# A change to a kernel

A Trainium2 kernel in raw Bass. Each change is traced through the code before it is run; then its result is given, and at the end why.

## The inputs

From the reference program:

~~~python
D_MODEL = 1024
BATCH = 1
SEQ = 128
DEPTH = 1
DEC_BATCH = 1
DEC_SEQ = 512
PAST_LEN = 128
GRID_W = 64
N_FOUR_GROUPS = 4
FOUR_GROUP = 128
FOUR_W = N_FOUR_GROUPS * FOUR_GROUP
N_HEADS = 4
HEAD_K = 128
HEAD_V = 128
HGRN_K_W = N_HEADS * HEAD_K
HGRN_V_W = N_HEADS * HEAD_V
D_FF = 2816
CHUNK = 32
N_MOD = 9
EPS = 1e-6
IN_COLS = FOUR_W + 3 * HGRN_K_W + 2 * HGRN_V_W + 2 * D_MODEL
kernel_name = "hybrid_fnet_hgrn2_macaron_diffusion_step"
_drawn_inputs = setup_inputs
def setup_inputs(seed: int = 0) -> dict:
    key = jax.random.key(seed)
    ks = jax.random.split(key, 17)
    n = jax.random.normal
    f32 = jnp.float32
    return {
        "x_prompt": n(ks[0], (BATCH, SEQ, D_MODEL), f32),
        "x_sample": n(ks[1], (DEC_BATCH, DEC_SEQ, D_MODEL), f32),
        "state_hgrn": 0.5 * n(ks[2], (DEC_BATCH, DEPTH, 2, N_HEADS, HEAD_K, HEAD_V), f32),
        "c": n(ks[3], (DEC_BATCH, D_MODEL), f32),
        "c_ctx": n(ks[4], (D_MODEL,), f32),
        "w_mod": 0.5 * D_MODEL ** -0.5 * n(ks[5], (DEPTH, D_MODEL, N_MOD * D_MODEL), f32),
        "b_mod": 0.01 * n(ks[6], (DEPTH, N_MOD * D_MODEL), f32),
        "norm_pre": 1.0 + 0.05 * n(ks[7], (DEPTH, 3, D_MODEL), f32),
        "norm_post": 1.0 + 0.05 * n(ks[8], (DEPTH, 3, D_MODEL), f32),
        "ffn_w_in": D_MODEL ** -0.5 * n(ks[9], (DEPTH, 2, D_MODEL, 2 * D_FF), f32),
        "ffn_w_out": D_FF ** -0.5 * n(ks[10], (DEPTH, 2, D_FF, D_MODEL), f32),
        "w_in": D_MODEL ** -0.5 * n(ks[11], (DEPTH, D_MODEL, IN_COLS), f32),
        "w_four": FOUR_W ** -0.5 * n(ks[12], (DEPTH, FOUR_W, D_MODEL), f32),
        "hgrn_gain": 1.0 + 0.05 * n(ks[13], (DEPTH, HGRN_V_W), f32),
        "w_hgrn": HGRN_V_W ** -0.5 * n(ks[14], (DEPTH, HGRN_V_W, D_MODEL), f32),
        "w_out": D_MODEL ** -0.5 * n(ks[15], (DEPTH, D_MODEL, D_MODEL), f32),
        "lb_logits": 0.5 * n(ks[16], (DEPTH + 1, 2, HGRN_K_W), f32),
    }
def setup_inputs(seed=0):
    import zlib
    import numpy as np
    out = dict(_drawn_inputs(seed))
    spreads = {}
    factors = {'state_hgrn': 8.0, 'norm_post': 3.451, 'hgrn_gain': 6.248}
    for name, (base, spread) in spreads.items():
        noise = np.random.default_rng([zlib.crc32(name.encode()), seed]).standard_normal(out[name].shape)
        drawn = base * np.exp(spread * noise) if base else spread * noise
        out[name] = __import__('jax').numpy.asarray(drawn.astype(out[name].dtype))
    for name, factor in factors.items():
        out[name] = (out[name] * factor).astype(out[name].dtype)
    return out
~~~

## The kernel

This version passes the check below. Parts that the changes do not touch are left out, as marked.

~~~python
import concourse.bass as bass
from concourse import mybir
P = 128
D = 1024
KT = D // P
CTX, LAT = 128, 512
T = CTX + LAT
HALF = T // 2
QT = T // 4
NCH = T // P
DFF = 2816
FT = DFF // P
NH = 4
NMOD = 9
EPS = 1e-6
TB = T * 4
W_IN_GATES = 3072
fp32 = mybir.dt.float32
fp32r = mybir.dt.float32r
u8 = mybir.dt.uint8
ACT = mybir.ActivationFunctionType
ALU = mybir.AluOpType
PHASES = [
    ("ffn0_in", FT, [1, 1]),
    ("ffn0_out", KT // 2, [1] * 6),
    ("mix_heads", NH // 2, [1] * 10),
    ("mix_u", NH // 2, [1, 1]),
    ("mix_merge", KT // 2, [1, 1, 2, 1, 1, 2]),
    ("mix_out", KT // 2, [1, 1]),
    ("ffn1_in", FT, [1, 1]),
    ("ffn1_out", KT // 2, [1] * 6),
]
MOD_EARLY = 4
MOD_LATE = NMOD * D // 512 - MOD_EARLY
MOD_AFTER = (3, 5, 6, 7)
MOD_LATE_FREE = MOD_LATE
HEAD_COLS = [512, 1024, 1536, 2048, 2560]
KEYS = [(0, 0), (0, 1), (0, 2), (0, 3), (1, 0), (1, 2), (1, 3), (1, 4)]
OUT_SPLIT = [(0, 8), (8, 7), (15, 7)]
class Phase:
    def __init__(self, slabs, dmas, bodies, kinds):
        self.base, self.raw0, self.bodies, self.kinds = slabs, list(dmas), bodies, kinds
        self.per = len(kinds)
        self.raw_per = [16 * sum(k for n, k in enumerate(kinds) if n % 2 == s) for s in (0, 1)]
    def slab(self, body, pos):
        return body * self.per + (self.base + pos)
    def raw_need(self, body, pos):
        body, pos = body + pos // self.per, pos % self.per
        s = pos % 2
        within = 16 * sum(k for n, k in enumerate(self.kinds[:pos + 1]) if n % 2 == s)
        return body * self.raw_per[s] + (self.raw0[s] + within)
def plan():
    out, slabs, dmas = {}, 0, [0, 0]
    for name, bodies, kinds in PHASES:
        ph = Phase(slabs, dmas, bodies, kinds)
        out[name] = ph
        slabs += bodies * ph.per
        dmas = [dmas[s] + bodies * ph.raw_per[s] for s in (0, 1)]
    return out, slabs
def hybrid_step_kernel(nc, x_prompt, x_sample, state_hgrn, c, c_ctx, w_mod, b_mod, norm_pre, norm_post,
                       ffn_w_in, ffn_w_out, w_in, w_four, hgrn_gain, w_hgrn, w_out, lb_logits,
                       t_const, t_dft, t_mask, y_prompt, y_sample, new_state):
    PLAN, NSLAB = plan()
    top = [(nc.sbuf_base + 31) // 32 * 32]
    def place(name, shape, dtype, at=None):
        size = mybir.dt.size(dtype)
        for n in shape[1:]:
            size *= n
        if at is None:
            at = top[0]
            top[0] = (at + size + 31) // 32 * 32
        return nc.alloc_sbuf_tensor_at(name, shape, dtype, offset=at)
    XT = place("XT", [P, KT, T], fp32)
# ... lines 74 to 76 left out
    Y = place("Y", [P, KT, T], fp32, at=h_at)
    mid_at = top[0]
    Mhi = place("Mhi", [P, FT, T], fp32r)
    Mlo = place("Mlo", [P, FT, T], fp32r)
    raw = [place(f"raw{s}", [P, KT, P], fp32) for s in (0, 1)]
    Whi = [place(f"Whi{s}", [P, KT, P], fp32r) for s in (0, 1)]
    Wlo = [place(f"Wlo{s}", [P, KT, P], fp32r) for s in (0, 1)]
    TT = [place(f"TT{s}", [P, T], fp32) for s in (0, 1, 2)]
    ident = place("ident", [P, P + 32], fp32)
    ones_d = place("ones_d", [P, P], fp32)
    SEL = place("SEL", [P, 4, P], fp32)
    RQ = place("RQ", [P, QT], fp32)
    VA = place("VA", [P, 120], fp32)
    VB = place("VB", [P, 36], fp32)
    MV = place("MV", [P, NMOD * KT, 2], fp32)
    Avec = place("Avec", [P, 3, KT, 2], fp32)
    Gvec = place("Gvec", [P, 3, KT, 2], fp32)
    LB = place("LB", [P, 5, 8], fp32)
    mask = place("mask", [P, 7, P], u8)
    assert top[0] <= nc.sbuf_usable_end, (top[0], nc.sbuf_usable_end)
    def tile_at(n):
        return mid_at + n * TB
# ... lines 99 to 103 left out
    modw = [place(f"modw{s}", [P, KT, 512], fp32, at=tile_at(11) + 16384 * s) for s in range(4)]
# ... lines 105 to 107 left out
    SW = [place(f"SW{s}", [P, KT, 32], fp32, at=late_at[1] + 16384 + 1024 * s) for s in (0, 1)]
    S2 = place("S2", [P, KT, 62], fp32, at=late_at[1] + 16384 + 2048)
    BT = [place(f"BT{s}", [P, T], fp32, at=tile_at(n)) for s, n in enumerate((37, 38, 39, 40, 41, 42))]
    BH = BT[3:6]
    OUTB = place("OUTB", [P, NCH, D], fp32, at=tile_at(0))
    Yhi = place("Yhi", [P, NH, T], fp32r, at=tile_at(0))
    Ylo = place("Ylo", [P, NH, T], fp32r, at=tile_at(4))
    UT = [place(f"UT{g}", [P, NCH, P], fp32, at=tile_at(18 + 4 * g)) for g in range(NH)]
    VRI = [place(f"VRI{g}", [P, 2, T], fp32, at=tile_at(n)) for g, n in enumerate((32, 34, 37, 40))]
    DFTS = place("DFTS", [P, 512], fp32, at=tile_at(36))
    DFTL = [[place(f"DFTL{part}{a}", [P, 512], fp32, at=tile_at(16 + 8 * part + 4 * (a // 2) + a % 2))
             for a in range(4)] for part in range(2)]
    QD = place("QD", [P, 2, NH, T], fp32, at=tile_at(8))
    KD = place("KD", [P, 2, NH, T], fp32, at=tile_at(16))
    FD = place("FD", [P, 2, NH, T], fp32, at=tile_at(24))
    VT = place("VT", [P, NCH, 512], fp32, at=tile_at(32))
    GT = place("GT", [P, NH, T], fp32, at=tile_at(36))
    AT = place("AT", [P, T], fp32, at=tile_at(0))
    KX = [place(f"KX{n}", [P, T], fp32, at=tile_at(1 + n)) for n in range(2)]
    OSQ = place("OSQ", [P, T], fp32, at=tile_at(3))
    OT = place("OT", [P, T], fp32, at=tile_at(7))
    maskf = place("maskf", [P, 7, P], fp32, at=tile_at(4))
    KTOK = place("KTOK", [P, 8, P], fp32, at=tile_at(40))
    SV = place("SV", [P, 2, 4, P], fp32, at=tile_at(40) + 4096)
    SO = place("SO", [P, 2, P], fp32, at=tile_at(40) + 8192)
# ... lines 133 to 136 left out
    PP = [nc.alloc_psum_tensor(f"PP{n}", [P, 2, 512], fp32) for n in range(4)]
    def halves(n):
        return PP[n][:, :, 0:HALF]
    def flat(n):
        return PP[n][:, :, :].rearrange("p a b -> p (a b)")
    def two(ap):
        return ap.rearrange("p (a b) -> p a b", a=2)
    sems = {}
    def sem(name):
        if name not in sems:
            sems[name] = nc.alloc_semaphore(name)
        return sems[name]
    raw_full = [sem("raw_full0"), sem("raw_full1")]
    hi_done, lo_done = sem("hi_done"), sem("lo_done")
    slab_done = sem("slab_done")
    TOK = [(0, 0, CTX), (1, CTX, T)]
    def level_ap(tensor, hd, first, tokens, h):
        base = tensor[:, 0, hd, first:first + tokens]
        return bass.AP(base.tensor, base.offset,
                       [[2 * NH * T, P], [2 * h, tokens // (2 * h)], [NH * T + h, 2], [1, h]])
    POOL_TILES = (0, 2, 4, 5)
    def x_new_need(b, n):
        if n in POOL_TILES:
            return sem("x_new_pool"), b * len(POOL_TILES) + POOL_TILES.index(n) + 1
        others = [m for m in range(KT) if m not in POOL_TILES]
        return sem("x_new_dve"), b * len(others) + others.index(n) + 1
    def pair_of(hd, lev):
        return 2 + (hd + lev) % 2
# ... lines 165 to 167 left out
    def _(sp):
# ... lines 169 to 179 left out
        for i in range(4):
            sp.dma_start(modw[i][:, :, :], wm[:, :, i * 512:(i + 1) * 512]).then_inc(sem(f"modw_in{i}"), 16)
        def load(ph, body, pos, parts, first=False):
            if not first:
                sp.wait_ge(lo_done, ph.slab(body, pos) - 1)
            for k0, kn, src in parts:
                sp.dma_start(raw[pos % 2][:, k0:k0 + kn, :], src).then_inc(raw_full[pos % 2], 16)
        def col(ap, start):
            return ap[:, :, bass.ds(start, P)]
        def ffn_in_pair(ph, w, j, first=False):
            load(ph, j, 0, [(0, KT, col(w, j * P))], first)
            load(ph, j, 1, [(0, KT, col(w, j * P + DFF))], first)
        def load_mod(i, s):
            sp.dma_start(modl[s][:, :, :], wm[:, :, bass.ds(i * 512, 512)]).then_inc(sem(f"modl_in{s}"), 16)
        def load_ffn_in(f):
            ph = PLAN[f"ffn{f}_in"]
            w = ffn_w_in[0, f].rearrange("(k p) n -> p k n", p=P)
            if f == 0:
                ffn_in_pair(ph, w, 0, first=True)
                sp.wait_ge(sem("mod_mm"), MOD_EARLY)
                sp.wait_ge(sem("h_ready"), KT)
                load_mod(MOD_EARLY, 0)
                load_mod(MOD_EARLY + 1, 1)
                with sp.Fori(0, MOD_LATE // 2 - 1) as jj:
                    for s in range(2):
                        ffn_in_pair(ph, w, jj * 2 + (1 + s))
                        sp.wait_ge(sem("mod_mm"), jj * 2 + (MOD_EARLY + s + 1))
                        load_mod(jj * 2 + (MOD_EARLY + 2 + s), s)
                with sp.Fori(MOD_LATE - 1, FT) as j:
# ... lines 209 to 212 left out
        def load_ffn_out(f):
            ph = PLAN[f"ffn{f}_out"]
            w = ffn_w_out[0, f].rearrange("(k p) n -> p k n", p=P)
            with sp.Fori(0, ph.bodies) as j:
                for n2 in range(2):
                    for s, (k0, kn) in enumerate(OUT_SPLIT):
                        load(ph, j, 3 * n2 + s, [(0, kn, w[:, k0:k0 + kn, bass.ds(j * 2 * P + n2 * P, P)])])
# ... lines 220 to 222 left out
        ph = PLAN["mix_heads"]
# ... lines 224 to 227 left out
        ph = PLAN["mix_u"]
# ... lines 229 to 231 left out
        ph = PLAN["mix_merge"]
# ... lines 233 to 240 left out
        ph = PLAN["mix_out"]
# ... lines 242 to 255 left out
    def _(pool):
        def split_lo(first, count):
            with pool.Fori(0, count // 2) as j:
                for s in range(2):
                    pool.wait_ge(hi_done, j * 2 + (first + s + 1))
                    nc.gpsimd.tensor_tensor(Wlo[s][:, :, :], raw[s][:, :, :], Whi[s][:, :, :].bitcast(fp32),
                                            ALU.subtract).then_inc(lo_done, 1)
        def boundary(b):
            for n in POOL_TILES:
                pool.wait_ge(sem("y_scaled"), b * KT + n + 1)
                nc.gpsimd.tensor_tensor(XT[:, n, :], XT[:, n, :], BT[n % 6][:, :], ALU.add)\
                    .then_inc(sem("x_new_pool"), 1)
        first = 0
        for b, name in enumerate(("mix_heads", "ffn1_in", None)):
            until = PLAN[name].base + 2 if name else NSLAB
            split_lo(first, until - first)
            boundary(b)
            first = until
    @block.tensor
    def _(pe):
        mm = nc.tensor.matmul
        def slab(ph, body, pos, rhs, outs, k_total=KT, first_slab=True, last_slab=True):
            pe.wait_ge(lo_done, ph.slab(body, pos) + 1)
            s = pos % 2
            count = {}
            last = None
            for k, ((hi, lo), out) in enumerate(zip(rhs, outs)):
                n = outs.count(out)
                seen = count.get(out, 0)
                count[out] = seen + 1
                for a, (w, x) in enumerate(((Whi[s], hi), (Whi[s], lo), (Wlo[s], hi))):
                    for half in range(2):
                        last = mm(PP[out][:, half, 0:HALF], w[:, k, :], x[:, half * HALF:(half + 1) * HALF],
                                  start=first_slab and seen == 0 and a == 0,
                                  stop=last_slab and seen == n - 1 and a == 2)
            last.then_inc(slab_done, 1)
        def first_slabs(ph, tiles, ready, before):
            for s in range(2):
                pe.wait_ge(lo_done, ph.slab(0, s) + 1)
            for k in range(KT):
                pe.wait_ge(sem(ready), before + k + 1)
                hi, lo = tiles[k]
                for s in range(2):
                    for a, (w, x) in enumerate(((Whi[s], hi), (Whi[s], lo), (Wlo[s], hi))):
                        for half in range(2):
                            m = mm(PP[s][:, half, 0:HALF], w[:, k, :], x[:, half * HALF:(half + 1) * HALF],
                                   start=k == 0 and a == 0, stop=k == KT - 1 and a == 2)
                    if k == KT - 1:
                        m.then_inc(slab_done, 1)
        h_tiles = [(Hhi[:, k, :], Hlo[:, k, :]) for k in range(KT)]
        def stat(src, pr, one, first=True, last=True):
            for q in range(4):
                m = mm(PP[pr][32 * q:32 * q + 32, 0, 0:QT], one[:, 0:32], src[:, q * QT:(q + 1) * QT],
                       start=first, stop=last)
            return m
        def spread(pr):
            for q in range(4):
                at = q % 2 * QT
                m = mm(PP[pr][:, q // 2, at:at + QT], SEL[:, q, :], RQ[:, :], start=True, stop=True)
            return m
        def spread_x(b):
            pe.wait_ge(sem("x_rstd"), b + 1)
            spread(2).then_inc(sem("x_spread"), 1)
        def transpose(out, in_):
            k = in_.shape[0]
            return nc.tensor.transpose(out, in_, ident[0:k, 0:k])
# ... lines 322 to 324 left out
        transpose(PP[2][:, 1, 0:36], rowsB[:, :]).then_inc(sem("vec_T"), 1)
        pe.wait_ge(sem("x_in"), 32)
        pe.wait_ge(sem("ones_set"), 2)
        def mod_slab(w, vec, first=False):
            for k in range(KT):
                q = k % 4
                m = mm(PP[3][32 * q:32 * q + 32, 0, :], vec(k), w[:, k, :], start=first and k < 4,
                       stop=k >= 4, skip_group_check=not first)
            m.then_inc(sem("mod_mm"), 1)
        def fold_mod(i, rows):
            pe.wait_ge(sem("modrow"), i + 1)
            for q in range(4):
                at = i * P + q * 32
                m = mm(PP[3][:, 1, at:at + 32], rows[:, q * P:(q + 1) * P], ident[:, P:P + 32],
                       start=True, stop=True)
            m.then_inc(sem("mod_fold"), 1)
        for n in range(KT):
            if n >= 2:
                pe.wait_ge(sem("x_sq"), n - 1)
            for ch in range(NCH):
                m = transpose(flat(n % 2)[:, ch * P:(ch + 1) * P], xtok[:, ch, n * P:(n + 1) * P])
            m.then_inc(sem("x_T"), 1)
            if n >= 1:
                pe.wait_ge(sem("x_sq"), n)
                stat(TT[(n - 1) % 2], 2, ones_d, n == 1, False).then_inc(sem("x_stat"), 1)
            if n in MOD_AFTER:
                i = MOD_AFTER.index(n)
                pe.wait_ge(sem(f"modw_in{i}"), 16)
                pe.wait_ge(sem("silu_c"), 2)
                mod_slab(modw[i], lambda k: S2[:, k, 30 - 2 * i:62 - 2 * i], i == 0)
        pe.wait_ge(sem("x_sq"), KT)
        stat(TT[(KT - 1) % 2], 2, ones_d, False, True).then_inc(sem("x_stat"), 1)
        spread_x(0)
        fold_mod(0, modrow)
        def ffn_in(f):
            ph = PLAN[f"ffn{f}_in"]
            def step(j, mod=None, first=False):
                if mod is not None:
                    jj, s = mod
                    pe.wait_ge(sem(f"modl_in{s}"), jj * 16 + 16)
                    pe.wait_ge(sem("sw_set"), j + 1)
                    mod_slab(modl[s], lambda k: SW[s][:, k, :], first)
                if first:
                    return
                pe.wait_ge(sem("gate_ready"), j + (f * FT + 1))
                slab(ph, j, 0, h_tiles, [0] * KT)
                pe.wait_ge(sem("hid_ready"), j + (f * FT + 1))
                slab(ph, j, 1, h_tiles, [1] * KT)
            first_slabs(ph, h_tiles, "h_ready", 2 * f * KT)
            if f == 0:
                pe.wait_ge(sem("modrow"), 1)
                step(0, (0, 0), first=True)
                step(1, (0, 1))
                with pe.Fori(1, MOD_LATE // 2) as jj:
                    for s in range(2):
                        step(jj * 2 + s, (jj, s))
                step(MOD_LATE)
                fold_mod(1, modrowl)
                with pe.Fori(MOD_LATE + 1, FT) as j:
                    step(j)
            else:
                with pe.Fori(1, FT) as j:
                    step(j)
        def ffn_out(f, y0):
            ph = PLAN[f"ffn{f}_out"]
            with pe.Fori(0, ph.bodies) as j:
                for n2 in range(2):
                    pe.wait_ge(sem("y_sq"), j * 2 + (y0 + n2 + 1))
                    for s, (k0, kn) in enumerate(OUT_SPLIT):
                        pe.wait_ge(sem("mid_lo"), f * FT + k0 + kn + 1)
                        slab(ph, j, 3 * n2 + s, [(Mhi[:, k, :], Mlo[:, k, :]) for k in range(k0, k0 + kn)],
                             [n2] * kn, first_slab=s == 0, last_slab=s == 2)
        def boundary(b, y0, last=False):
            pe.wait_ge(sem("acc_done"), y0 + KT + 2)
            stat(TT[2], 3, ones_d).then_inc(sem("y_stat"), 1)
# ... lines 400 to 416 left out
        boundary(0, 0)
        heads, first = PLAN["mix_heads"], PLAN["mix_heads"].base
        def quarter(i, part):
            s = i % 2
# ... lines 421 to 423 left out
            for k in (2 * part, 2 * part + 1):
                hi, lo = h_tiles[k]
                for a, (w, x) in enumerate(((Whi[s], hi), (Whi[s], lo), (Wlo[s], hi))):
                    for half in range(2):
                        m = mm(PP[s][:, half, 0:HALF], w[:, k, :], x[:, half * HALF:(half + 1) * HALF],
# ... lines 429 to 431 left out
        def token_major(i):
            s = i % 2
            pe.wait_ge(sem("t_ready"), i + 1)
            for ch in range(NCH):
                m = transpose(flat(s)[:, ch * P:(ch + 1) * P], TT[s][:, ch * P:(ch + 1) * P])
            m.then_inc(sem("tok_T"), 1)
        def diagonal(hd):
            pe.wait_ge(sem("ks_ready"), hd + 1)
            if hd:
                pe.wait_ge(sem("o_std"), hd)
            for ch in range(NCH):
                cols = slice(ch * P, (ch + 1) * P)
                m = mm(flat(pair_of(hd, 0))[:, cols], KX[0][:, cols], QD[:, 0, hd, cols], start=True, stop=True)
            m.then_inc(sem("lev_mm"), 1)
        def level(hd, lev):
# ... lines 447 to 455 left out
            for ch in range(NCH):
                m = mm(flat(pair_of(hd, lev))[:, ch * P:(ch + 1) * P], KX[lev % 2][:, ch * P:(ch + 1) * P],
                       level_ap(QD, hd, ch * P, P, 1 << (lev - 1)), start=True, stop=True)
            m.then_inc(sem("lev_mm"), 1)
        def keys_to_tokens(hd):
            pe.wait_ge(sem("upd_done"), 8 * hd + 8)
            pe.wait_ge(sem("at_done"), 7 * hd + 6)
            for e, (d, ch) in enumerate(KEYS):
                m = transpose(flat(pair_of(hd, 0))[:, e * P:(e + 1) * P], KD[:, d, hd, ch * P:(ch + 1) * P])
            m.then_inc(sem("kT"), 1)
        def key_values(hd):
            pe.wait_ge(sem("ktok"), hd + 1)
            pe.wait_ge(sem("t_free"), 5 * hd + 4 + 2)
            pe.wait_ge(sem("at_done"), 7 * hd + 7)
            for e, (d, ch) in enumerate(KEYS):
                m = mm(flat(pair_of(hd, 1))[:, e * P:(e + 1) * P], KTOK[:, e, :], VT[:, ch, hd * P:(hd + 1) * P],
                       start=True, stop=True)
            m.then_inc(sem("kv_mm"), 1)
        def outputs(hd):
            pe.wait_ge(sem("sv_done"), hd + 1)
            for ch in range(NCH):
                out = flat(pair_of(hd, 0))[:, ch * P:(ch + 1) * P]
                m = mm(out, VT[:, ch, hd * P:(hd + 1) * P], AT[:, ch * P:(ch + 1) * P], start=True, stop=ch == 0)
                if ch:
                    mm(out, SV[:, 0, ch - 1, :], QD[:, 1, hd, ch * P:(ch + 1) * P], start=False, stop=False)
                    m = mm(out, SV[:, 1, 4 - ch, :], QD[:, 0, hd, ch * P:(ch + 1) * P], start=False, stop=True)
            m.then_inc(sem("o_mm"), 1)
        def output_stat(hd):
            pe.wait_ge(sem("o_sq"), hd + 1)
            stat(OSQ, pair_of(hd, 1), ones_d).then_inc(sem("o_stat"), 1)
        def output_spread(hd):
            pe.wait_ge(sem("o_rstd"), hd + 1)
            spread(pair_of(hd, 0)).then_inc(sem("o_spread"), 1)
        first_slabs(heads, h_tiles, "h_ready", KT)
        for h in range(NH + 1):
            for t in range(20 if h < NH else 16):
                if h or t >= 8:
                    quarter(5 * h + t // 4, t % 4)
                if h and t % 2 and t <= 11:
                    level(h - 1, (t + 3) // 2)
                if h and t == 12:
                    keys_to_tokens(h - 1)
                if h and t == 13:
# ... lines 499 to 519 left out
        def pos_dft(g):
            if g >= 2:
                pe.wait_ge(sem("v_re"), g - 1)
                pe.wait_ge(sem("v_im"), g - 1)
            pr, bank = 2 * (g % 2), g % 2
            mm(PP[pr][:, 0, 0:P], UT[g][:, 0, :], DFTS[:, 256:384], start=True, stop=True)
            mm(PP[pr][:, 0, P:2 * P], UT[g][:, 0, :], DFTS[:, 384:512], start=True, stop=True)
            for part, out in ((0, PP[pr][:, 1, :]), (1, PP[1][:, bank, :])):
                for a in range(4):
                    m = mm(out, UT[g][:, 1 + a, :], DFTL[part][a][:, :], start=a == 0, stop=a == 3)
            m.then_inc(sem("v_ready"), 1)
        def ch_dft(g):
            pe.wait_ge(sem("v_re"), g + 1)
            pe.wait_ge(sem("v_im"), g + 1)
            if g:
                pe.wait_ge(sem("ylo_done"), g)
            for half in range(2):
                cols = slice(half * HALF, (half + 1) * HALF)
                mm(PP[3][:, half, 0:HALF], DFTS[:, 0:P], VRI[g][:, 0, cols], start=True, stop=False)
                m = mm(PP[3][:, half, 0:HALF], DFTS[:, P:2 * P], VRI[g][:, 1, cols], start=False, stop=True)
            m.then_inc(sem("yf_ready"), 1)
        pos_dft(0)
# ... lines 542 to 548 left out
        ph = PLAN["mix_merge"]
        fh = [(Yhi[:, k, :], Ylo[:, k, :]) for k in range(NH)] + [(Ohi[:, k, :], Olo[:, k, :]) for k in range(NH)]
        with pe.Fori(0, ph.bodies) as j:
            for n2 in range(2):
                pe.wait_ge(sem("ga_ready"), j * 2 + (n2 + 1))
                slab(ph, j, 3 * n2, h_tiles, [0] * KT)
                pe.wait_ge(sem("gb_ready"), j * 2 + (n2 + 1))
                slab(ph, j, 3 * n2 + 1, h_tiles, [1] * KT)
                pe.wait_ge(sem("ylo_done"), NH)
                pe.wait_ge(sem("o_done"), NH)
                pe.wait_ge(sem("branch_b"), j * 2 + (n2 + 1))
                slab(ph, j, 3 * n2 + 2, fh, [2] * NH + [3] * NH)
        ph = PLAN["mix_out"]
        mg = [(MGhi[:, k, :], MGlo[:, k, :]) for k in range(KT)]
        pe.wait_ge(sem("ga_ready"), KT + 1)
        pe.wait_ge(sem("gb_ready"), KT + 1)
        first_slabs(ph, mg, "mg_done", 1)
        with pe.Fori(1, ph.bodies) as j:
            for s in range(2):
                pe.wait_ge(sem("y_sq"), j * 2 + (KT + s + 1))
                slab(ph, j, s, mg, [s] * KT)
        boundary(1, KT)
        ffn_in(1)
        ffn_out(1, 2 * KT)
        boundary(2, 2 * KT, last=True)
    @block.scalar
    def _(act):
        A = nc.scalar.activation
        def rms(pr, features=D):
            return A(RQ[:, :], PP[pr][:, 0, 0:QT], ACT.Sqrt, bias=EPS, scale=float(D // features))
        def split_hi(ph, body, pos):
            act.wait_ge(raw_full[pos % 2], ph.raw_need(body, pos + 2))
            A(Whi[pos % 2][:, :, :], raw[pos % 2][:, :, :], ACT.Copy).then_inc(hi_done, 1)
        def slab_wait(ph, body, pos):
            act.wait_ge(slab_done, ph.slab(body, pos) + 1)
        act.wait_ge(sem("vec_T"), 2)
        act.wait_ge(sem("s2_zero"), 1)
        A(VA[:, :], PP[2][:, 0, 0:120], ACT.Copy).then_inc(sem("vec_evac"), 1)
        A(VB[:, :], PP[2][:, 1, 0:36], ACT.Copy).then_inc(sem("vec_evac"), 1)
        A(TT[2][:, 1:2], PP[2][:, 0, 0:1], ACT.Copy).then_inc(sem("gate_ready"), 1)
        A(TT[2][:, 2:3], PP[2][:, 0, 0:1], ACT.Copy).then_inc(sem("mid_hi"), 1)
        A(TT[2][:, 3:4], PP[2][:, 0, 0:1], ACT.Copy).then_inc(sem("ga_ready"), 1)
        A(TT[2][:, 4:5], PP[2][:, 0, 0:1], ACT.Copy).then_inc(sem("gb_ready"), 1)
        A(TT[2][:, 5:6], PP[2][:, 0, 0:1], ACT.Copy).then_inc(sem("y_sq"), 2)
        A(S2[:, :, 30], PP[2][:, 1, 28:36], ACT.Silu).then_inc(sem("silu_c"), 1)
        A(S2[:, :, 31], PP[2][:, 1, 20:28], ACT.Silu).then_inc(sem("silu_c"), 1)
        act.wait_ge(sem("lb_max"), 1)
        A(LB[:, 1:3, :], LB[:, 1:3, :], ACT.Exp).then_inc(sem("lb_exp"), 1)
# ... lines 597 to 604 left out
        def mod_rows(slabs, rows):
            act.wait_ge(sem("mod_mm"), slabs)
            A(rows[:, :], PP[3][:, 0, :], ACT.Copy).then_inc(sem("modrow"), 1)
        mod_rows(MOD_EARLY, modrow)
        ph = PLAN["ffn0_in"]
        for s in range(2):
            act.wait_ge(raw_full[s], 16)
            A(Whi[s][:, :, :], raw[s][:, :, :], ACT.Copy).then_inc(hi_done, 1)
        def make_h(b):
# ... lines 614 to 618 left out
            def full(n):
                act.wait_ge(sem("h_scaled"), b * KT + n + 1)
                if n >= 3:
                    act.wait_ge(sem("h_ready"), b * KT + n - 2)
                for cond, t0, t1 in TOK:
                    m = A(BH[n % 3][:, t0:t1], BT[n % 3][:, t0:t1], ACT.Identity,
                          bias=MV[:, 3 * b * KT + n, cond:cond + 1], scale=Avec[:, b, n, cond:cond + 1])
                m.then_inc(sem("h_full"), 1)
# ... lines 627 to 640 left out
                else:
                    act.wait_ge(*x_new_need(b, n))
                    if n >= 2:
                        act.wait_ge(sem("x_stat"), (b + 1) * KT + n - 1)
                    A(TT[n % 2][:, :], XT[:, n, :], ACT.Square).then_inc(sem("x_sq"), 1)
        def ffn_in(f):
            ph = PLAN[f"ffn{f}_in"]
            def step(j):
                slab_wait(ph, j, 0)
                act.wait_ge(sem("hid_ready"), j + (f * FT + 1))
                A(two(TT[0][:, :]), halves(0), ACT.Silu).then_inc(sem("gate_ready"), 1)
                split_hi(ph, j, 0)
                slab_wait(ph, j, 1)
                split_hi(ph, j, 1)
                act.wait_ge(sem("hid_ready"), j + (f * FT + 2))
                A(Mhi[:, bass.ds(j, 1), :], TT[1][:, :].rearrange("p (a b) -> p a b", a=1), ACT.Copy)\
                    .then_inc(sem("mid_hi"), 1)
            if f == 0:
                with act.Fori(0, MOD_LATE) as j:
                    step(j)
                mod_rows(MOD_EARLY + MOD_LATE, modrowl)
                with act.Fori(MOD_LATE, FT) as j:
                    step(j)
            else:
                with act.Fori(0, FT) as j:
                    step(j)
        def evac_y(j, n2, y0):
            b = y0 // KT
            act.wait_ge(sem("acc_done"), j * 2 + (y0 + n2 + 1))
            n = j * 2 + n2
            A(two(TT[n2][:, :]), halves(n2), ACT.Square).then_inc(sem("y_square"), 1)
            for cond, half, c0, c1 in ((0, 0, 0, CTX), (1, 0, CTX, HALF), (1, 1, 0, HALF)):
                m = A(Y[:, bass.ds(n, 1), half * HALF + c0:half * HALF + c1], PP[n2][:, half:half + 1, c0:c1],
                      ACT.Copy, scale=Gvec[:, b, bass.ds(n, 1), cond])
            m.then_inc(sem("y_sq"), 1)
        def ffn_out(f, y0, last=False):
            ph = PLAN[f"ffn{f}_out"]
            bodies = ph.bodies - 1 if last else ph.bodies
            act.wait_ge(sem("mod_set"), 2)
            with act.Fori(0, bodies) as j:
                for n2 in range(2):
                    for s in range(3):
                        slab_wait(ph, j, 3 * n2 + s)
                        split_hi(ph, j, 3 * n2 + s)
                    evac_y(j, n2, y0)
            if last:
                for n2 in range(2):
                    for s in range(3):
                        slab_wait(ph, bodies, 3 * n2 + s)
                        if 3 * n2 + s < 4:
                            split_hi(ph, bodies, 3 * n2 + s)
                    evac_y(bodies, n2, y0)
        make_h(0)
# ... lines 694 to 696 left out
        make_h(1)
        act.wait_ge(sem("h_ready"), 2 * KT)
        act.dma_start(maskf[:, :, :], t_mask).then_inc(sem("mask_in"), 16)
        def fourier_re(g):
            act.wait_ge(sem("v_ready"), g + 1)
            pr = 2 * (g % 2)
            A(VRI[g][:, :, 0:P], PP[pr][:, 0, 0:2 * P].rearrange("p (a b) -> p a b", a=2), ACT.Copy)
            A(VRI[g][:, 0, P:T], PP[pr][:, 1, :], ACT.Copy).then_inc(sem("v_re"), 1)
        def fourier_hi(g):
            act.wait_ge(sem("yf_ready"), g + 1)
            A(two(Yhi[:, g, :]), halves(3), ACT.Copy).then_inc(sem("yhi_done"), 1)
        heads = PLAN["mix_heads"]
        def evac_slab(i):
            s = i % 2
            act.wait_ge(slab_done, heads.base + i + 1)
            act.wait_ge(sem("t_free"), i + 1)
            func = ACT.Copy if i >= 5 * NH or i % 5 == 3 else ACT.Sigmoid
            A(two(TT[s][:, :]), halves(s), func).then_inc(sem("t_ready"), 1)
            split_hi(heads, 0, i)
        def level_keys(hd, lev):
            if lev == 1:
                act.wait_ge(sem("ks_ready"), hd + 1)
                if hd:
                    act.wait_ge(sem("lev_mm"), 8 * hd)
            else:
                act.wait_ge(sem("upd_done"), 8 * hd + lev)
                act.wait_ge(sem("lev_mm"), 8 * hd + lev - 1)
            h = 1 << (lev - 1)
            A(KX[lev % 2][:, :].rearrange("p (b e c) -> p b e c", e=2, c=h), level_ap(KD, hd, 0, T, h),
              ACT.Copy).then_inc(sem("kx_ready"), 1)
        def load_states(hd):
            for d in range(2):
                act.dma_start(SV[:, d, 0, :], state_hgrn[0, 0, d, hd]).then_inc(sem("state_in"), 16)
        def token_keys(hd):
            act.wait_ge(sem("kT"), hd + 1)
            for bank in range(2):
                m = A(KTOK[:, 4 * bank:4 * bank + 4, :],
                      PP[pair_of(hd, 0)][:, bank, :].rearrange("p (a b) -> p a b", a=4), ACT.Copy)
            m.then_inc(sem("ktok"), 1)
        def context_states(hd):
            act.wait_ge(sem("kv_mm"), hd + 1)
            if hd:
                act.wait_ge(sem("state_out"), 32 * hd)
            pr = pair_of(hd, 1)
            A(SO[:, :, :], PP[pr][:, :, 0:P], ACT.Copy).then_inc(sem("so_ready"), 1)
            act.wait_ge(sem("so_ready"), hd + 1)
            for d in range(2):
                act.dma_start(new_state[0, 0, d, hd], SO[:, d, :]).then_inc(sem("state_out"), 16)
        def output_square(hd):
            act.wait_ge(sem("o_mm"), hd + 1)
            A(OSQ[:, :], flat(pair_of(hd, 0))[:, 0:T], ACT.Square).then_inc(sem("o_sq"), 1)
            if hd + 1 < NH:
                load_states(hd + 1)
        def output_std(hd):
            act.wait_ge(sem("o_stat"), hd + 1)
            rms(pair_of(hd, 1), P).then_inc(sem("o_std"), 1)
        def output_hi(hd):
            act.wait_ge(sem("o_full"), hd + 1)
            A(Ohi[:, hd, :], OT[:, :], ACT.Copy).then_inc(sem("o_hi"), 1)
# ... lines 756 to 798 left out
        ph = PLAN["mix_merge"]
# ... lines 800 to 813 left out
        ph = PLAN["mix_out"]
# ... lines 815 to 825 left out
    def _(dve):
        V = nc.vector
        chain = [0]
        def link(ins):
            chain[0] += 1
            ins.then_inc(sem("dve_chain"), 1)
            dve.wait_ge(sem("dve_chain"), chain[0])
        V.memset(S2[:, :, :], 0.0).then_inc(sem("s2_zero"), 1)
        V.memset(ones_d[:, :], 1.0 / D).then_inc(sem("ones_set"), 1)
        link(V.memset(SEL[:, :, :], 0.0))
# ... lines 836 to 838 left out
        V.memset(spare[:, 1:2], 0.0).then_inc(sem("hid_ready"), 1)
        V.memset(spare[:, 6:7], 0.0).then_inc(sem("mid_lo"), 1)
        V.memset(spare[:, 7:8], 0.0).then_inc(sem("mg_done"), 1)
        V.memset(spare[:, 2:3], 0.0).then_inc(sem("mg_ready"), 1)
        V.memset(spare[:, 3:4], 0.0).then_inc(sem("branch_b"), 1)
# ... lines 844 to 854 left out
        def mod_vectors(block_at, t0, slabs):
            for cond in range(2):
                sums = PP[3][:, 1, block_at:block_at + P].rearrange("p (q i c) -> p i q c", q=4, c=2)
                link(V.tensor_tensor(MV[:, t0:t0 + 4 * slabs, cond].rearrange("p (i q) -> p i q", q=4),
                                     sums[:, 0:slabs, :, cond],
                                     VA[:, t0:t0 + 4 * slabs].rearrange("p (i q) -> p i q", q=4), ALU.add))
        def gains(b, pre_part, post_part):
            for cond in range(2):
                sc = MV[:, (3 * b + 1) * KT:(3 * b + 2) * KT, cond]
                gt = MV[:, (3 * b + 2) * KT:(3 * b + 3) * KT, cond]
                pre = VA[:, 72 + b * KT:72 + (b + 1) * KT]
                post = VA[:, 96 + b * KT:96 + (b + 1) * KT]
                if pre_part:
                    link(V.scalar_tensor_tensor(Avec[:, b, :, cond], sc, 1.0, pre, ALU.add, ALU.mult))
                if post_part:
                    link(V.scalar_tensor_tensor(Gvec[:, b, :, cond], gt, 1.0 if b == 1 else 0.5, post,
                                                ALU.mult, ALU.mult))
        def make_h(b):
# ... lines 873 to 880 left out
            def scaled(n):
                if n >= 3:
                    dve.wait_ge(sem("h_full"), b * KT + n - 2)
                V.tensor_tensor(two(BT[n % 3][:, :]), two(XT[:, n, :]), halves(2), ALU.mult).then_inc(sem("h_scaled"), 1)
            for n in range(3):
                scaled(n)
            for n in range(KT):
                dve.wait_ge(sem("h_hi"), b * KT + n + 1)
                V.tensor_tensor(Hlo[:, n, :], BH[n % 3][:, :], Hhi[:, n, :].bitcast(fp32), ALU.subtract)\
                    .then_inc(sem("h_ready"), 1)
                if n + 3 < KT:
                    scaled(n + 3)
# ... lines 893 to 897 left out
            def scaled(n):
                if n >= 6:
                    dve.wait_ge(*x_new_need(b, n - 6))
                V.tensor_tensor(two(BT[n % 6][:, :]), two(Y[:, n, :]), halves(3), ALU.mult)\
                    .then_inc(sem("y_scaled"), 1)
# ... lines 903 to 909 left out
        def ffn_in(f):
            ph = PLAN[f"ffn{f}_in"]
            def step(j):
                dve.wait_ge(slab_done, ph.slab(j, 1) + 1)
                dve.wait_ge(sem("gate_ready"), j + (f * FT + 2))
                dve.wait_ge(sem("mid_hi"), j + (f * FT + 1))
                dve.wait_ge(sem("mid_lo"), j + (f * FT + 1))
                V.tensor_tensor(two(TT[1][:, :]), two(TT[0][:, :]), halves(1), ALU.mult)\
                    .then_inc(sem("hid_ready"), 1)
                dve.wait_ge(sem("mid_hi"), j + (f * FT + 2))
                V.tensor_tensor(Mlo[:, bass.ds(j, 1), :], TT[1][:, :].rearrange("p (a b) -> p a b", a=1),
                                Mhi[:, bass.ds(j, 1), :].bitcast(fp32), ALU.subtract).then_inc(sem("mid_lo"), 1)
            if f == 0:
                def window(i, s):
                    V.tensor_copy(SW[s][:, :, :], S2[:, :, bass.ds(30 - 2 * i if isinstance(i, int) else i * -2 + 30, 32)])\
                        .then_inc(sem("sw_set"), 1)
                dve.wait_ge(sem("silu_c"), 2)
                dve.wait_ge(sem("h_ready"), KT)
                for s in range(2):
                    window(s, s)
                with dve.Fori(0, MOD_LATE // 2) as jj:
                    for s in range(2):
                        step(jj * 2 + s)
                        dve.wait_ge(sem("mod_mm"), jj * 2 + (MOD_EARLY + s + 1))
                        window(jj * 2 + (s + 2), s)
                step(MOD_LATE)
                dve.wait_ge(sem("mod_fold"), 2)
                mod_vectors(P, 2 * KT, MOD_LATE)
                gains(0, False, True)
                gains(1, True, True)
                gains(2, True, True)
                V.memset(LB[:, 0, 0:1], 0.0).then_inc(sem("mod_set"), 1)
                with dve.Fori(MOD_LATE + 1, FT) as j:
                    step(j)
            else:
                with dve.Fori(0, FT) as j:
                    step(j)
        def acc(j, n2, y0):
            dve.wait_ge(sem("y_square"), j * 2 + (y0 + n2 + 1))
            dve.wait_ge(sem("acc_done"), j * 2 + (y0 + n2 + 2))
            V.tensor_tensor(TT[2][:, :], TT[2][:, :], TT[n2][:, :], ALU.add).then_inc(sem("acc_done"), 1)
        def ffn_out(f, y0, last=False):
            ph = PLAN[f"ffn{f}_out"]
            link(V.memset(TT[2][:, :], 0.0))
            bodies = ph.bodies - 1 if last else ph.bodies
            with dve.Fori(0, bodies) as j:
                for n2 in range(2):
                    acc(j, n2, y0)
            if last:
                for n2 in range(2):
                    acc(bodies, n2, y0)
# ... lines 961 to 965 left out
        def fourier_im(g):
            dve.wait_ge(sem("v_ready"), g + 1)
            V.tensor_copy(VRI[g][:, 1, P:T], PP[1][:, g % 2, :]).then_inc(sem("v_im"), 1)
        def fourier_lo(g):
            dve.wait_ge(sem("yhi_done"), g + 1)
            V.tensor_tensor(two(Ylo[:, g, :]), halves(3), two(Yhi[:, g, :]).bitcast(fp32), ALU.subtract)\
                .then_inc(sem("ylo_done"), 1)
# ... lines 973 to 975 left out
        def blocks(tensor, hd, array, h, side):
            return tensor[:, array, hd, :].rearrange("p (b c) -> p b c", c=2 * h)[:, :, side * h:(side + 1) * h]
        def totals(hd, array, h, side):
            ap = blocks(FD, hd, array, h, side)[:, :, 0:1]
            return ap.to_broadcast([P, T // (2 * h), h]) if h > 1 else ap
        def gated(i, dst):
            dve.wait_ge(sem("t_ready"), i + 1)
            V.tensor_tensor(two(dst), two(TT[i % 2][:, :]), halves(i % 2), ALU.mult).then_inc(sem("t_free"), 1)
        def gate_and_keys(i, d):
            hd = i // 5
            dve.wait_ge(sem("t_ready"), i + 1)
            at = d * NH + hd
            link(V.tensor_scalar(FD[:, 1 - d, hd, :], TT[i % 2][:, :], LB[:, 4, at:at + 1], LB[:, 3, at:at + 1],
                                 ALU.mult, ALU.add))
            V.tensor_scalar(KD[:, d, hd, :], FD[:, 1 - d, hd, :], -1.0, 1.0, ALU.mult, ALU.add)\
                .then_inc(sem("t_free"), 1)
            dve.wait_ge(sem("t_free"), i + 3)
        def token_copy(i, dst):
            dve.wait_ge(sem("tok_T"), i // 5 + 1 if i < 5 * NH else i - 4 * NH + 1)
            V.tensor_copy(dst, flat(i % 2)[:, 0:T].rearrange("p (a b) -> p a b", a=NCH)).then_inc(sem("t_free"), 1)
# ... lines 996 to 1028 left out
        def output_gated(hd):
            dve.wait_ge(sem("o_sq"), hd + 1)
            if hd:
                dve.wait_ge(sem("o_done"), hd)
            V.scalar_tensor_tensor(OT[:, :], flat(pair_of(hd, 0))[:, 0:T], VB[:, hd:hd + 1], GT[:, hd, :],
                                   ALU.mult, ALU.mult).then_inc(sem("o_gated"), 1)
            dve.wait_ge(sem("o_std"), hd + 1)
            V.reciprocal(RQ[:, :], RQ[:, :]).then_inc(sem("o_rstd"), 1)
        def output_norm(hd):
            dve.wait_ge(sem("o_spread"), hd + 1)
            dve.wait_ge(sem("o_gated"), hd + 1)
            V.tensor_tensor(two(OT[:, :]), two(OT[:, :]), halves(pair_of(hd, 0)), ALU.mult).then_inc(sem("o_full"), 1)
        def output_lo(hd):
            dve.wait_ge(sem("o_hi"), hd + 1)
            V.tensor_tensor(Olo[:, hd, :], OT[:, :], Ohi[:, hd, :].bitcast(fp32), ALU.subtract)\
                .then_inc(sem("o_done"), 1)
# ... lines 1045 to 1091 left out
        ph = PLAN["mix_merge"]
        with dve.Fori(0, ph.bodies) as j:
            for n2 in range(2):
                dve.wait_ge(slab_done, ph.slab(j, 3 * n2 + 2) + 1)
                dve.wait_ge(sem("gb_ready"), j * 2 + (n2 + 2))
                V.tensor_tensor(two(TT[0][:, :]), two(TT[0][:, :]), halves(2), ALU.mult).then_inc(sem("branch_a"), 1)
                V.tensor_tensor(two(TT[1][:, :]), two(TT[1][:, :]), halves(3), ALU.mult).then_inc(sem("branch_b"), 1)
                dve.wait_ge(sem("branch_a"), j * 2 + (n2 + 1))
                dve.wait_ge(sem("branch_b"), j * 2 + (n2 + 2))
                dve.wait_ge(sem("mg_done"), j * 2 + (n2 + 1))
                V.tensor_tensor(TT[2][:, :], TT[0][:, :], TT[1][:, :], ALU.add).then_inc(sem("mg_ready"), 1)
                dve.wait_ge(sem("mg_hi"), j * 2 + (n2 + 1))
                V.tensor_tensor(MGlo[:, bass.ds(j * 2 + n2, 1), :], TT[2][:, :].rearrange("p (a b) -> p a b", a=1),
                                MGhi[:, bass.ds(j * 2 + n2, 1), :].bitcast(fp32), ALU.subtract)\
                    .then_inc(sem("mg_done"), 1)
        ph = PLAN["mix_out"]
        dve.wait_ge(sem("mg_done"), KT + 1)
        link(V.memset(TT[2][:, :], 0.0))
        with dve.Fori(0, ph.bodies) as j:
# ... lines 1111 to 1119 left out
_INS = ["x_prompt", "x_sample", "state_hgrn", "c", "c_ctx", "w_mod", "b_mod", "norm_pre", "norm_post", "ffn_w_in",
        "ffn_w_out", "w_in", "w_four", "hgrn_gain", "w_hgrn", "w_out", "lb_logits"]
_OUTS = [(1, 128, 1024), (1, 512, 1024), (1, 1, 2, 4, 128, 128)]
# ... lines 1123 to 1137 left out
def kernel(**inputs):
# ... lines 1139 to 1145 left out
    for name, a in feed:
        arrays[f"in_{name}"] = a
        args.append(nc.dram_tensor(f"in_{name}", a.shape, _mybir.dt.from_np(a.dtype), kind="ExternalInput").ap())
    for i, shape in enumerate(_OUTS):
        args.append(nc.dram_tensor(f"out_{i}", shape, _mybir.dt.float32, kind="ExternalOutput").ap())
# ... lines 1151 to 1154 left out
~~~

## The check

Each version is built for the chip and then run in the instruction-level simulator with its race detector on. The run must end, and the outputs must be finite and agree with the reference within bounds. A version can fail by a data race, a semaphore race, a deadlock, NaN or inf, wrong values, a read of memory that it has not written, or a refusal by the build. The simulator fills memory that was never written with NaN and refuses most reads of bytes that still belong to an earlier tile.

## Change 1, to the kernel above

~~~diff
--- before.py
+++ after.py
@@ -32,7 +32,7 @@
 ]
 MOD_EARLY = 4
 MOD_LATE = NMOD * D // 512 - MOD_EARLY
-MOD_AFTER = (3, 5, 6, 7)
+MOD_AFTER = (4, 5, 7, None)
 MOD_LATE_FREE = MOD_LATE
 HEAD_COLS = [512, 1024, 1536, 2048, 2560]
 KEYS = [(0, 0), (0, 1), (0, 2), (0, 3), (1, 0), (1, 2), (1, 3), (1, 4)]
@@ -274,12 +274,14 @@
     @block.tensor
     def _(pe):
         mm = nc.tensor.matmul
-        def slab(ph, body, pos, rhs, outs, k_total=KT, first_slab=True, last_slab=True):
+        def slab(ph, body, pos, rhs, outs, first_slab=True, last_slab=True, ready=None):
             pe.wait_ge(lo_done, ph.slab(body, pos) + 1)
             s = pos % 2
             count = {}
             last = None
             for k, ((hi, lo), out) in enumerate(zip(rhs, outs)):
+                if ready:
+                    pe.wait_ge(sem(ready[0]), ready[1] + k + 1)
                 n = outs.count(out)
                 seen = count.get(out, 0)
                 count[out] = seen + 1
@@ -289,12 +291,12 @@
                                   start=first_slab and seen == 0 and a == 0,
                                   stop=last_slab and seen == n - 1 and a == 2)
             last.then_inc(slab_done, 1)
-        def first_slabs(ph, tiles, ready, before):
+        def first_slabs(ph, b):
             for s in range(2):
                 pe.wait_ge(lo_done, ph.slab(0, s) + 1)
             for k in range(KT):
-                pe.wait_ge(sem(ready), before + k + 1)
-                hi, lo = tiles[k]
+                pe.wait_ge(sem("h_ready"), b * KT + k + 1)
+                hi, lo = h_tiles[k]
                 for s in range(2):
                     for a, (w, x) in enumerate(((Whi[s], hi), (Whi[s], lo), (Wlo[s], hi))):
                         for half in range(2):
@@ -331,6 +333,10 @@
                 m = mm(PP[3][32 * q:32 * q + 32, 0, :], vec(k), w[:, k, :], start=first and k < 4,
                        stop=k >= 4, skip_group_check=not first)
             m.then_inc(sem("mod_mm"), 1)
+        def early_mod(i):
+            pe.wait_ge(sem(f"modw_in{i}"), 16)
+            pe.wait_ge(sem("silu_c"), 2)
+            mod_slab(modw[i], lambda k: S2[:, k, 30 - 2 * i:62 - 2 * i], i == 0)
         def fold_mod(i, rows):
             pe.wait_ge(sem("modrow"), i + 1)
             for q in range(4):
@@ -348,12 +354,10 @@
                 pe.wait_ge(sem("x_sq"), n)
                 stat(TT[(n - 1) % 2], 2, ones_d, n == 1, False).then_inc(sem("x_stat"), 1)
             if n in MOD_AFTER:
-                i = MOD_AFTER.index(n)
-                pe.wait_ge(sem(f"modw_in{i}"), 16)
-                pe.wait_ge(sem("silu_c"), 2)
-                mod_slab(modw[i], lambda k: S2[:, k, 30 - 2 * i:62 - 2 * i], i == 0)
+                early_mod(MOD_AFTER.index(n))
         pe.wait_ge(sem("x_sq"), KT)
         stat(TT[(KT - 1) % 2], 2, ones_d, False, True).then_inc(sem("x_stat"), 1)
+        early_mod(MOD_EARLY - 1)
         spread_x(0)
         fold_mod(0, modrow)
         def ffn_in(f):
@@ -370,7 +374,7 @@
                 slab(ph, j, 0, h_tiles, [0] * KT)
                 pe.wait_ge(sem("hid_ready"), j + (f * FT + 1))
                 slab(ph, j, 1, h_tiles, [1] * KT)
-            first_slabs(ph, h_tiles, "h_ready", 2 * f * KT)
+            first_slabs(ph, 2 * f)
             if f == 0:
                 pe.wait_ge(sem("modrow"), 1)
                 step(0, (0, 0), first=True)
@@ -486,7 +490,7 @@
         def output_spread(hd):
             pe.wait_ge(sem("o_rstd"), hd + 1)
             spread(pair_of(hd, 0)).then_inc(sem("o_spread"), 1)
-        first_slabs(heads, h_tiles, "h_ready", KT)
+        first_slabs(heads, 1)
         for h in range(NH + 1):
             for t in range(20 if h < NH else 16):
                 if h or t >= 8:
@@ -562,7 +566,8 @@
         mg = [(MGhi[:, k, :], MGlo[:, k, :]) for k in range(KT)]
         pe.wait_ge(sem("ga_ready"), KT + 1)
         pe.wait_ge(sem("gb_ready"), KT + 1)
-        first_slabs(ph, mg, "mg_done", 1)
+        slab(ph, 0, 0, mg, [0] * KT, ready=("mg_done", 1))
+        slab(ph, 0, 1, mg, [1] * KT)
         with pe.Fori(1, ph.bodies) as j:
             for s in range(2):
                 pe.wait_ge(sem("y_sq"), j * 2 + (KT + s + 1))
@@ -647,9 +652,9 @@
             ph = PLAN[f"ffn{f}_in"]
             def step(j):
                 slab_wait(ph, j, 0)
+                split_hi(ph, j, 0)
                 act.wait_ge(sem("hid_ready"), j + (f * FT + 1))
                 A(two(TT[0][:, :]), halves(0), ACT.Silu).then_inc(sem("gate_ready"), 1)
-                split_hi(ph, j, 0)
                 slab_wait(ph, j, 1)
                 split_hi(ph, j, 1)
                 act.wait_ge(sem("hid_ready"), j + (f * FT + 2))
@@ -709,10 +714,13 @@
         def evac_slab(i):
             s = i % 2
             act.wait_ge(slab_done, heads.base + i + 1)
+            if i < 2:
+                split_hi(heads, 0, i)
             act.wait_ge(sem("t_free"), i + 1)
             func = ACT.Copy if i >= 5 * NH or i % 5 == 3 else ACT.Sigmoid
             A(two(TT[s][:, :]), halves(s), func).then_inc(sem("t_ready"), 1)
-            split_hi(heads, 0, i)
+            if i >= 2:
+                split_hi(heads, 0, i)
         def level_keys(hd, lev):
             if lev == 1:
                 act.wait_ge(sem("ks_ready"), hd + 1)
~~~

### Trace

**1. The hunks in order.**
- `MOD_AFTER` becomes (4, 5, 7, None): three early mod slabs sit inside the x-transpose loop, and `early_mod(MOD_EARLY - 1)` follows the last x stat. Touches modw0..3, S2, PP[3] bank 0, `mod_mm`.
- `slab` loses `k_total` and gains `ready`.
- `first_slabs(ph, b)` is fixed to `h_tiles` and `h_ready`. Calls: `2 * f`, and 1 for heads.
- mix_out's first body becomes two `slab` calls, the first with `ready=("mg_done", 1)`. Touches PP[0], PP[1], `slab_done`.
- ACT `ffn_in.step`: `split_hi(ph, j, 0)` moves ahead of the `hid_ready` wait and the Silu. Touches Whi[0], raw[0], `hi_done`.
- ACT `evac_slab`: for i < 2 the split moves ahead of the `t_free` wait and the evacuation.

**2. Early mod slabs.** n=4 gives index 0, n=5 index 1, n=7 index 2; None never equals n; index 3 comes after the loop. So i runs 0, 1, 2, 3 and `mod_mm` reaches 4. Only i=0 carries `start` for k<4, one clear per quadrant of PP[3] bank 0, before every other mod matmul. The Trainium skill's page on PSUM says a start clears bits over the bank and the quadrants written; stat matmuls go to PP[2], another bank, so the sums survive the interleaving. The values are unchanged.

**3. Can the late fourth slab hang?** ACT runs `act.wait_ge(sem("mod_mm"), slabs)` with 4 in `mod_rows`. PE reaches `early_mod(3)` after `x_sq` >= 8 and the last stat. Its own waits are `modw_in3` (a DMA issued up front) and `silu_c` >= 2, incremented by ACT ahead of the lines that precede `mod_rows`. `spread_x(0)` then needs `x_rstd`, and `fold_mod(0)` needs `modrow` >= 1, the latter downstream of `mod_mm` = 4. Nothing asked of ACT before `mod_rows` depends on slab 3, as far as the lines show. No cycle.

**4. Is modw3 overwritten before its later read?** modw covers tile 11 plus 65536 bytes, that is up to about tile 36.6 with 2560-byte tiles. BT starts at tile 37. The modl loads wait `mod_mm` >= 4. Mlo tile 22 at ffn step 0 follows `slab_done` >= 2, which PE reaches after slab 3. ACT writes modrow after `mod_mm` = 4. make_h work that uses the spread comes after PE's `spread`, behind slab 3 in PE order; matmuls complete in issue order. Closed.

**5. `slab` and `first_slabs` signatures.** Printed callers of `slab` pass five positional arguments and keywords `first_slab`, `last_slab`; none passes `k_total`. `h_tiles` is assigned after the `def first_slabs` but before any call, so the closure resolves. Thresholds: f=0 gives b=0, waits 1..8; heads b=1, waits 9..16 (old `before` = KT); f=1 gives b=2, waits 17..24 (old 2*KT). Identical.

**6. mix_out's first body.** Slab 0 waits `lo_done` for base+1, then `mg_done` >= 2, 3, ..., 9. The old form was `before + k + 1` with before=1, the same. `mg_done` starts at 1 from the memset and gains one per merge n, so 9 is reached after the eighth. DVE increments it on Mglo's subtract, itself after `mg_hi`, so MGhi is covered too. Slab 1 reads all of mg without waiting; PE is already past `mg_done` 9 in slab 0. Flags: `start` at seen=0, a=0 for each half's bank; `stop` at seen=7, a=2. Good.

**7. Does the earlier `slab_done` for slab 0 open anything?** Before, slab 0's increment came at k=7, just ahead of slab 1's k=7 matmuls. Now ACT can evacuate PP[0] and write TT[0] and Y[0] during all of slab 1. PP[0] and PP[1] are different banks. TT[0] was last read by DVE's merge add, which precedes `mg_done` 9. Could Y share bytes with MG, whose placement is not printed? The loop from j=1 reads every MG tile after Y[0] and Y[1] have been written, so an overlap there would already spoil later bodies; and slab 1 runs beside the Y[0] write just as j=1's second slab does beside Y[2]. ACT's refill of Whi[0] waits `slab_done` of slab 0, while slab 1 uses Whi[1]. `slab_done` still counts in slab order. Closed.

**8. `ffn_in` split first: hazards.** The new order is `slab_wait(ph, j, 0)`, split, `hid_ready`, Silu. Whi[0] is rewritten once slab (j,0) has completed; its next PE use waits `lo_done`. The earlier Pool read of Whi[0] finished, since that slab's matmuls had waited `lo_done`. PP[0] is not rewritten before the Silu: slab(j+1,0) waits `gate_ready` >= j+(f*FT+2), which only Silu j supplies. So an earlier `lo_done` cannot let PE through. `hi_done` still goes even slab, odd slab.

**9. `ffn_in` split first: deadlock?** Silu j now depends on raw for pair j+1. In f=0 SP puts, ahead of pair j+1, the wait `mod_mm` >= j+4.
- j=0: pair 1 needs `mod_mm` >= 4, `h_ready` >= 8 and `lo_done` >= 1; all precede the end of slab 0.
- j=1: pair 2 is behind `mod_mm` >= 5, done in PE's `step(0, ..., first=True)`.
- j=7: pair 8 is behind `mod_mm` >= 11; PE's mod slab inside step 6 makes 11, before slab (7,0).
- j=13: pair 14 lies in the second loop, last printed wait 16, already met; its body is left out.
- j=21: `raw_need` with pos 2 runs into ffn_out slab 0, whose kind is also 1.

`load` waits `lo_done` for slab n-2 only, already split before it was multiplied. DVE's window needs `mod_mm`, which PE issues ahead of `gate_ready`. No path from SP's loads back to Silu j, so the move adds no cycle.

**10. `evac_slab`, i = 0 and 1.** `slab_done` >= base+1 or base+2 comes from `first_slabs`. The split writes Whi[i] from raw[i] for slab i+2; PE is done with Whi[i]. `raw_need(0, 2)` and `(0, 3)` lie within the ten kinds; the loads wait `lo_done` on slabs 0 and 1, satisfied. TT and PP are untouched by the split, so the `t_free` wait protects nothing in it.

**11. Does the earlier `lo_done` free quarter(2) to overwrite PP[0] before ACT reads it?** Previously `hi_done` for slab 2 followed ACT's evacuation of slab 0 on its in-order queue; now it does not. PE's `quarter` waits are left out. But even in the old order `lo_done` said nothing of DVE: `gated` reads `halves(i % 2)` and `token_copy` reads `flat(i % 2)` after `t_ready`, both ending in `t_free`. `lo_done` alone could never cover those, so a wait tied to `t_free` is needed there for the general i; `evac_slab`'s `t_free` >= i+1 is exactly slab i-2's release (`key_values` uses 5*hd+4+2, two initial counts). A `t_free` increment for slab 0 follows `t_ready` 1, hence ACT's read. The point rests on an unprinted line for i=2 and 3, but the printed lines argue that it holds.

**12. Weighing.** Every counted wait keeps its value, and no new name is read before it is written. The riskiest new access is quarter(2)'s write of PP[0] against the Sigmoid of slab 0, closed by the `t_free` increment that follows `t_ready`, with the caveat that the wait line is unseen. Next is Silu's dependence on the following raw load, closed by `mod_mm` >= j+4 being met before slab (j,0). The version is expected to pass.

Verdict before the run: it passes the check (chance of passing: 83 in 100).

### Result

The version failed with a data race.

~~~text
PsumBankConflict: PSUM bank conflict (core 0): PE WRITE(PP0) and the earlier Activation READ(PP0) both use PSUM bank 0, partitions 0-31, and nothing orders them: the earlier instruction is Activation instruction #141 and engine PE is only synchronized with Activation instructions through #140.
Prior Instruction I-5012 : ACT Activation wait:S[hid_ready]>=R[Activation_tmp_5003] out=[dt.float32@TT0_61_set:[[640, 128], [1, 640]]] in=[dt.float32@PP0_set:[[1024, 128], [512, 2], [1, 320]], 0, 1, 0] func=ActivationFunctionType.Silu  update:S[gate_ready]++1
Current Instruction I-1552 :  PE Matmult wait:S[lo_done]>=R[PE_tmp_1549] out=[dt.float32@PP0_set:[[1024, 128], [1, 320]]] in=[dt.float32r@Mhi_53_set:[[14080, 128], [1, 320]], dt.float32r@Whi0_57_set:[[1024, 128], [1, 128]]] start_tensor_calc=True stop_tensor_calc=False tile_size=(128, 128) tile_position=(0, 0) 
~~~

## Trying a fix

The PE line writes bank 0 of PP0 from Mhi with start set: `ffn_out`'s first slab. The ACT line is the Silu of `ffn_in`, reading PP0. PE is synchronized through Activation #140; the Silu is #141. Moving `split_hi(ph, j, 0)` ahead of the Silu set this off: at j=21 it splits `ffn_out` slab 0, so that slab's `lo_done` no longer implies the last Silu. The other waits do not either: `y_sq` is already 2 (f=0) or 18 (f=1) against 1 or 17, and `mid_lo` asks only for hidden tile 7. PE needs Silu 21's count: `gate_ready` starts at 1 and gains 22 per `ffn_in`, so `(f + 1) * FT + 1`. A wait in `ffn_out` keeps the early split. In `evac_slab`, `quarter`'s left-out waits likely include `t_free`.

~~~diff
--- before.py
+++ after.py
@@ -392,4 +392,5 @@
         def ffn_out(f, y0):
             ph = PLAN[f"ffn{f}_out"]
+            pe.wait_ge(sem("gate_ready"), (f + 1) * FT + 1)
             with pe.Fori(0, ph.bodies) as j:
                 for n2 in range(2):
~~~

The wait is for 23 or 45, exactly the count after Silu 21, so PE cannot open PP[0] before that read ends. Silu 21 needs slab (21,0), `hid_ready` and the raw load of `ffn_out` slab 0, all issued without `ffn_out`'s matmuls, so no cycle forms. PP[1] is first written after `mid_lo` reaches all hidden tiles. The remaining risk is a fault hidden later, chiefly in `quarter`'s unseen waits for slabs 2 and 3. Chance of passing: 87 in 100.

The patched version passed the check.

The run confirms that ordering `ffn_out` behind Silu 21 removes the race, and it shows no second fault; the patched version was not run on a chip. The patch cures the fault: only PE's start on PP[0] is held, and the early split stays whole. One line serves both f. The remark on `quarter` guesses at left-out lines; the pass fits it but does not show which wait protects slabs 2 and 3.

## Why change 1 failed

The deciding rule is in the Trainium skill's page on PSUM: a TensorE write and a ScalarE read of one bank and quadrant must be ordered, since the chip does not arbitrate; if the two overlap it raises an error, and the data read can be wrong. Before the change ACT's FIFO queue put the Silu ahead of the split, so `lo_done` carried that order to PE. On a chip Pool's subtract may leave the Silu time, but nothing guarantees it.

The trace in hindsight. Step 8 is false where it says "slab(j+1,0) waits `gate_ready` >= j+(f*FT+2), which only Silu j supplies. So an earlier `lo_done` cannot let PE through." That holds for j=0 to 20. At j=21 there is no slab(22,0), and the next writer of PP[0] belongs to another phase.

Step 9 reached that very trip, noting that `raw_need` "runs into ffn_out slab 0", but tested it only for deadlock. Evaluating the printed waits of `ffn_out` there would have shown the gap.

Step 11 asked the right question of `evac_slab`, but step 12 then ranked that place as the riskiest and left the phase boundary unvisited. The wait counts of steps 5, 6 and 9 recount correctly.

To carry over. When a refill that signals another engine is moved ahead of a PSUM read on the same queue, follow the last trip into the next phase and check that its first writer of that bank waits for the read by some other semaphore.
